# A change to a kernel

A Trainium2 kernel in Tile. Each change is traced through the code before it is run; then its result is given, and at the end why.

## The inputs

From the reference program:

~~~python
D_MODEL = 1024
BATCH = 1
SEQ = 1024
DEPTH = 1
CHUNK = 64
GMLP_BLOCK = 128
GMLP_GROUPS = 4
GMLP_WIDTH = D_MODEL
GMLP_GROUP_DIM = GMLP_WIDTH // GMLP_GROUPS
SB_HEADS = 16
SB_HEAD_DIM = 64
SB_WIDTH = SB_HEADS * SB_HEAD_DIM
SB_QBLOCK = 128
D_FF = 2816
N_BRANCHES = 2
D_IN = 2 * GMLP_WIDTH + 3 * SB_WIDTH + N_BRANCHES * D_MODEL
EPS = 1e-6
kernel_name = "hybrid_gmlp_stickbreaking_macaron_block"
_drawn_inputs = setup_inputs
def setup_inputs(seed: int = 0) -> dict:
    key = jax.random.key(seed)
    ks = jax.random.split(key, 24)
    f32 = jnp.float32
    def nrm(k, shape, fan_in):
        return jax.random.normal(k, shape, f32) * (fan_in ** -0.5)
    def gain(k, shape):
        return 1.0 + 0.05 * jax.random.normal(k, shape, f32)
    L = DEPTH
    return {
        "x": jax.random.normal(ks[0], (BATCH, SEQ, D_MODEL), f32),
        "ff1_norm": gain(ks[1], (L, D_MODEL)),
        "ff1_w_gate": nrm(ks[2], (L, D_MODEL, D_FF), D_MODEL),
        "ff1_w_up": nrm(ks[3], (L, D_MODEL, D_FF), D_MODEL),
        "ff1_w_down": nrm(ks[4], (L, D_FF, D_MODEL), D_FF),
        "mix_norm": gain(ks[5], (L, D_MODEL)),
        "w_in": nrm(ks[6], (L, D_MODEL, D_IN), D_MODEL),
        "b_gate": 0.05 * jax.random.normal(ks[7], (L, N_BRANCHES * D_MODEL), f32),
        "gmlp_ln_g": gain(ks[8], (L, GMLP_GROUPS, GMLP_GROUP_DIM)),
        "gmlp_ln_b": 0.05 * jax.random.normal(ks[9], (L, GMLP_GROUPS, GMLP_GROUP_DIM), f32),
        "gmlp_w_s": nrm(ks[10], (L, GMLP_GROUPS, GMLP_BLOCK, GMLP_BLOCK), GMLP_BLOCK),
        "gmlp_b_s": 1.0 + 0.1 * jax.random.normal(ks[11], (L, GMLP_GROUPS, GMLP_BLOCK), f32),
        "w_branch_a": nrm(ks[12], (L, GMLP_WIDTH, D_MODEL), GMLP_WIDTH),
        "w_branch_b": nrm(ks[13], (L, SB_WIDTH, D_MODEL), SB_WIDTH),
        "w_out": nrm(ks[14], (L, D_MODEL, D_MODEL), D_MODEL),
        "ff2_norm": gain(ks[15], (L, D_MODEL)),
        "ff2_w_gate": nrm(ks[16], (L, D_MODEL, D_FF), D_MODEL),
        "ff2_w_up": nrm(ks[17], (L, D_MODEL, D_FF), D_MODEL),
        "ff2_w_down": nrm(ks[18], (L, D_FF, D_MODEL), D_FF),
        "final_norm": gain(ks[19], (D_MODEL,)),
    }
def setup_inputs(seed=0):
    import zlib
    import numpy as np
    out = dict(_drawn_inputs(seed))
    spreads = {}
    factors = {'b_gate': 5.74, 'gmlp_ln_g': 4.546, 'gmlp_ln_b': 4.081, 'ff2_norm': 3.284}
    for name, (base, spread) in spreads.items():
        noise = np.random.default_rng([zlib.crc32(name.encode()), seed]).standard_normal(out[name].shape)
        drawn = base * np.exp(spread * noise) if base else spread * noise
        out[name] = __import__('jax').numpy.asarray(drawn.astype(out[name].dtype))
    for name, factor in factors.items():
        out[name] = (out[name] * factor).astype(out[name].dtype)
    return out
~~~

## The kernel

This version passes the check below. Parts that the changes do not touch are left out, as marked.

~~~python
from contextlib import ExitStack
import concourse.bass as bass
import concourse.tile as tile
from concourse import mybir
from concourse.masks import make_identity
F32 = mybir.dt.float32
F32R = mybir.dt.float32r
AF = mybir.ActivationFunctionType
ALU = mybir.AluOpType
PSUM = bass.MemoryType.PSUM
P = 128
S = 1024
D = 1024
DFF = 2816
NK = D // P
NT = S // P
HALF = 512
NHEAD = 16
HD = 64
EPS = 1e-6
XNB = 5
GAT = 4
KPB, BTB, WTB, DVB = 3, 6, 3, 4
FCH = 2
C_U, C_V, C_Q, C_K, C_VV, C_GA, C_GB = 0, 1024, 2048, 3072, 4096, 5120, 6144
class Kernel:
    def __init__(self, ctx, tc, a, out):
        self.tc, self.nc, self.a, self.out, self.ctx = tc, tc.nc, a, out, ctx
        pool = lambda name, bufs, **k: ctx.enter_context(tc.tile_pool(name=name, bufs=bufs, **k))
        self.dram = pool("dram", 1, space=bass.MemoryType.DRAM)
        self.const = pool("const", 1)
        self.hp = pool("hp", 4)
    def mixer_psum(self, tag, name):
        bufs = {"p0": 3, "p1": 2, "p2": 2, "p3": 1}[tag]
        return self.ps.tile([P, HALF], F32, tag=tag, bufs=bufs, name=name)
    def load_w(self, src, a, b, early=False):
        nc = self.nc
        raw = self.wp.tile([P, 1024], F32, tag="raw", bufs=2, name="raw")
        nc.sync.dma_start(out=raw.rearrange("p (a b) -> p a b", a=a), in_=src)
        wr = self.wp.tile([P, 2, 1024], F32R, tag="wr", bufs=3, name="wr")
        nc.scalar.copy(wr[:, 0, :], raw)
        (nc.gpsimd if early else nc.vector).tensor_tensor(wr[:, 1, :], raw, wr[:, 0, :].bitcast(F32), op=ALU.subtract)
        v = wr.rearrange("p t (a b) -> p t a b", a=a)
        return v[:, 0], v[:, 1]
    def load_cols(self, w, c0, kt0=0, nk=NK, n=P, early=False):
        src = w[kt0 * P:(kt0 + nk) * P, c0:c0 + n].rearrange("(k p) c -> p k c", p=P)
        return self.load_w(src, nk, n, early)
    def mm3(self, ps, lh, ll, rh, rl, first, last):
        mm = self.nc.tensor.matmul
        mm(ps, lhsT=lh, rhs=rh, start=first, stop=False)
        mm(ps, lhsT=lh, rhs=rl, start=False, stop=False)
        mm(ps, lhsT=ll, rhs=rh, start=False, stop=last)
    def split(self, hi, lo, src):
        self.nc.scalar.copy(hi, src)
        self.nc.vector.tensor_tensor(lo, src, hi.bitcast(F32), op=ALU.subtract)
    def proj_t(self, tag, wh, wl, half, rhs=None):
        ps = self.psum(tag, "pj")
        for k in range(NK):
            rh, rl = rhs(k, half) if rhs else (self.h[half][part][:, k, :] for part in range(2))
            self.mm3(ps, wh[:, k, :], wl[:, k, :], rh, rl, k == 0, k == NK - 1)
        return ps
    def proj_halves(self, *ws):
        ps = [self.psum("p0", "pj") for _ in ws]
        for q in range(2):
            qs = slice(q * 256, q * 256 + 256)
            for o, (wh, wl) in zip(ps, ws):
                for k in range(NK):
                    self.mm3(o[:, qs], wh[:, k, :], wl[:, k, :], *(self.h[0][part][:, k, qs] for part in range(2)), k == 0, k == NK - 1)
        return ps
    def utile(self, name, dt=F32, shape=(P, HALF)):
        return self.up.tile(list(shape), dt, tag="u", name=name)
    def gtile(self, name, dt=F32):
        return self.gp.tile([P, HALF], dt, tag="v", bufs=8, name=name)
    def rstd(self, x2):
        nc = self.nc
        ss = self.np_.tile([P, 2], F32, tag="ss", name="ss")
        sq = self.psum("p3", "sq")
        for i in range(2):
            nc.scalar.activation(sq, x2[i], AF.Square, accum_out=ss[:, i:i + 1])
        r = self.np_.tile([P, 2], F32, tag="rs", name="rs")
        nc.vector.tensor_scalar(r[:, 0:1], ss[:, 0:1], ss[:, 1:2], 1.0 / D, op0=ALU.add, op1=ALU.mult)
        nc.vector.tensor_scalar(r[:, 0:1], r[:, 0:1], EPS, None, op0=ALU.add)
        nc.gpsimd.tensor_tensor(r[:, 1:2], r[:, 0:1], self.neghalf, op=ALU.pow)
# ... lines 84 to 94 stand in the diff
    def gain(self, g):
        t = [self.utile("gain") for _ in range(2)]
        for i in range(2):
            self.nc.sync.dma_start(out=t[i], in_=g[i * HALF:(i + 1) * HALF].partition_broadcast(P))
# ... lines 99 to 111 stand in the diff
            self.split(o[0], o[1], ps.rearrange("p (k c) -> p k c", k=4))
    def form(self, pool, tag, bufs, src):
        f = pool.tile([P, 2, HALF], F32R, tag=tag, bufs=bufs, name=tag)
        self.split(f[:, 0, :], f[:, 1, :], src)
        return f
    def sums(self, tile, a11, a12, a21, a22):
        tt = self.nc.vector.tensor_tensor
        s1, s2, s3, s4 = (tile() for _ in range(4))
        tt(s1, a21, a22, op=ALU.add)
        tt(s2, s1, a11, op=ALU.subtract)
        tt(s3, a11, a21, op=ALU.subtract)
        tt(s4, a12, s2, op=ALU.subtract)
        return s1, s2, s3, s4
    def mm3f(self, ps, lh, ll, rh, rl, first, last):
        mm = self.nc.tensor.matmul
        mm(ps, lhsT=lh, rhs=rh, start=first, stop=False, skip_group_check=True)
# ... lines 128 to 140 stand in the diff
                nc.sync.dma_start(out=x, in_=xsrc[t * P:(t + 1) * P, :])
                return x
# ... lines 143 to 153 stand in the diff
                    for k in range(4):
# ... lines 155 to 234 stand in the diff
                        uhi, ulo = tile("act", 5), tile("act", 5)
                        tt(uhi, d, v, op=ALU.add)
                        product(d, s4, "B22", False)
                        tt(ulo, v, e, op=ALU.subtract)
                        lo = gated(glo, ulo)
# ... lines 240 to 343 stand in the diff
            half, c = t // 4, (t % 4) * P
            ps = self.psum(tags[t % 2], "pd")
            for k in range(FCH):
                ah, al = act[k, half]
                self.mm3(ps, ah[:, c:c + P], al[:, c:c + P], wds[i][0][:, k, :], wds[i][1][:, k, :], k == 0, k == FCH - 1)
            nc.vector.tensor_tensor(x[t][i], ps, x[t][i], op=ALU.add)
        if after is None:
            for i in range(2):
                for t in range(NT):
                    piece(t, i)
        else:
            for t in range(NT):
                for i in range(2):
                    piece(t, i)
                after(t)
    def attention(self, ap, ydram):
        nc, w_in = self.nc, self.a["w_in"][0]
        def proj_v(quad):
            units = [self.load_cols(w_in, C_VV + quad * 256, kt0, 4, 256) for kt0 in (0, 4)]
            vt = []
            for t in range(NT):
                half, c = t // 4, (t % 4) * P
                ps = self.psum("p1", "pv")
                for k in range(NK):
                    wh, wl = units[k // 4]
                    hh, hl = (self.h[half][part][:, k, c:c + P] for part in range(2))
                    self.mm3(ps[:, :256], hh, hl, wh[:, k % 4, :], wl[:, k % 4, :], k == 0, k == NK - 1)
                pool = ap if quad % 2 else self.gp
                v = pool.tile([P, 4, 2, HD], F32R, tag="v", bufs=8, name="v")
                self.split(v[:, :, 0, :], v[:, :, 1, :], ps[:, :256].rearrange("p (h d) -> p h d", h=4))
                vt.append(v)
            return vt
        def proj_qk(pair):
            lo, hi = slice(0, HD), slice(HD, P)
            kl = [ap.tile([P, S], F32R, tag="kl", bufs=3, name="kl") for _ in range(2)]
            q = [ap.tile([P, S], F32R, tag="q", bufs=3, name="q") for _ in range(2)]
            kh = [ap.tile([P, S], F32R, tag="kh", bufs=3, name="kh") for _ in range(2)]
            wh, wl = self.load_cols(w_in, C_Q + pair * P)
            for half in range(2):
                cs = slice(half * HALF, (half + 1) * HALF)
                ps = self.proj_t("p1", wh, wl, half)
                for e, (own, other) in enumerate(((lo, hi), (hi, lo))):
                    self.split(q[e][own, cs], q[e][other, cs], ps[own, :])
            wh, wl = self.load_cols(w_in, C_K + pair * P)
            for half in range(2):
                cs = slice(half * HALF, (half + 1) * HALF)
                ps = self.proj_t("p1", wh, wl, half)
                for e, (own, other) in enumerate(((lo, hi), (hi, lo))):
                    self.split(kh[e][own, cs], kl[e][own, cs], ps[own, :])
                    for k in (kh[e], kl[e]):
                        nc.sync.dma_start(out=k[other, cs].bitcast(F32), in_=k[own, cs].bitcast(F32))
            return [(q[e], kh[e], kl[e]) for e in range(2)]
        def head(hd, q, kh, kl, vt):
            hq, e = hd % 4, hd % 2
            own = slice(e * HD, e * HD + HD)
            other = slice(HD - e * HD, P - e * HD)
            for c in range(4):
                if c % 2 == 0:
                    av = self.psum("p3", "av")
                wts = []
                for b in (2 * c, 2 * c + 1):
                    kend = (b + 1) * P
                    kp = ap.tile([P, S], F32, tag="kp", bufs=KPB, name="kp")
                    bts = []
                    for s0 in range(0, kend, HALF):
                        n = min(HALF, kend - s0)
                        z = self.psum("p0", "z")
                        nc.tensor.matmul(z[:, :n], lhsT=q[:, b * P:(b + 1) * P], rhs=kh[:, s0:s0 + n], start=True, stop=False)
                        nc.tensor.matmul(z[:, :n], lhsT=q[:, b * P:(b + 1) * P], rhs=kl[:, s0:s0 + n], start=False, stop=True)
                        bt = ap.tile([P, HALF], F32, tag="bt", bufs=BTB, name="bt")
                        nc.scalar.activation(kp[:, s0:s0 + n], z[:, :n], AF.Sigmoid, scale=-(HD ** -0.5))
                        nc.scalar.activation(bt[:, :n], z[:, :n], AF.Sigmoid, scale=HD ** -0.5)
                        bts.append(bt)
                    dk = kp[:, b * P:kend]
                    db = bts[-1][:, (b % 4) * P:(b % 4 + 1) * P]
                    for d, fill in ((dk, 1.0), (db, 0.0)):
                        nc.gpsimd.affine_select(d, d, pattern=[[-1, P]], compare_op=ALU.is_gt, fill=fill, base=0, channel_multiplier=1)
                    rev = kp[:, 0:kend][:, ::-1]
                    nc.vector.tensor_tensor_scan(rev, rev, rev, 1.0, op0=ALU.mult, op1=ALU.bypass)
                    for i, bt in enumerate(bts):
                        n = min(HALF, kend - 1 - i * HALF)
                        eng = nc.vector if i == 1 and b >= DVB else nc.gpsimd
                        eng.tensor_tensor(bt[:, :n], bt[:, :n], kp[:, i * HALF + 1:i * HALF + 1 + n], op=ALU.mult)
                    wts.append(bts)
                ac = (c % 2) * 256
                for j0 in range(0, 2 * c + 2, 2):
                    diag = j0 == 2 * c
                    n = 384 if diag else 512
                    tr = self.psum("p2", "tr")
# ... lines 433 to 439 left out
                    wt = ap.tile([P, 2, HALF], F32R, tag="wt", bufs=WTB, name="wt")
                    self.split(wt[:, 0, :n], wt[:, 1, :n], tr[:, :n])
                    for jj in range(2):
                        lhs = vt[j0 + jj][:, hq].rearrange("p t d -> p (t d)")
                        o0 = P if diag and jj == 1 else 0
                        for part in range(2):
                            nc.tensor.matmul(
                                av[:, ac + o0:ac + 256], lhsT=lhs, rhs=wt[:, part, jj * 256:jj * 256 + 256 - o0],
                                start=j0 + jj + part == 0, stop=diag and jj == 1 and part == 1,
                            )
                if c % 2 == 1:
                    cs = slice((c // 2) * HALF, (c // 2 + 1) * HALF)
                    y = ap.tile([P, HALF], F32, tag="y", bufs=1, name="y")
                    nc.scalar.copy(y[own, :], av[other, :])
                    nc.vector.tensor_tensor(y[own, :], av[own, :], y[own, :], op=ALU.add)
                    nc.sync.dma_start(out=ydram[hd * HD:(hd + 1) * HD, cs], in_=y[own, :])
# ... lines 456 to 458 left out
        for pair in range(npair):
            for e in range(2):
                head(2 * pair + e, *qk[pair][e], vts[pair // 2])
            if pair % 2 == 1 and pair + 1 < npair:
                vts[pair // 2 + 1] = proj_v(pair // 2 + 1)
            if pair + 1 < npair:
                qk[pair + 1] = proj_qk(pair + 1)
    def gmlp(self, bs):
        nc, a, w_in = self.nc, self.a, self.a["w_in"][0]
        def uv_part(g):
# ... lines 469 to 473 left out
            for b in range(NT):
                if b == 4:
                    u_part(g, 0, ut)
                ps = self.psum("p1", "pv")
                half, c = b // 4, (b % 4) * P
                for k in range(NK):
                    wh, wl = units[k // 4]
                    hh, hl = (self.h[half][part][:, k, c:c + P] for part in range(2))
                    self.mm3(ps[:, :256], hh, hl, wh[:, k % 4, :], wl[:, k % 4, :], k == 0, k == NK - 1)
                vg = self.np_.tile([P, 256], F32, tag="xn", bufs=XNB, name="vg")
                nc.scalar.activation(vg, ps[:, :256], AF.Gelu)
                st = self.np_.tile([P, 6], F32, tag="st", bufs=2, name="st")
                nc.vector.bn_stats(st, vg)
                mv = self.np_.tile([P, 4], F32, tag="mv", bufs=2, name="mv")
                nc.vector.bn_aggr(mv[:, 0:2], st)
                nc.vector.tensor_scalar(mv[:, 2:3], mv[:, 1:2], EPS, None, op0=ALU.add)
                nc.gpsimd.tensor_tensor(mv[:, 3:4], mv[:, 2:3], self.neghalf, op=ALU.pow)
                nc.vector.tensor_scalar(vg, vg, mv[:, 0:1], mv[:, 3:4], op0=ALU.subtract, op1=ALU.mult)
                nc.vector.tensor_tensor(vg, vg, lg[:, 0, :], op=ALU.mult)
                nc.vector.tensor_tensor(vg, vg, lg[:, 1, :], op=ALU.add)
                v = self.utile("vl", F32R, (P, 2, 256))
                self.split(v[:, 0, :], v[:, 1, :], vg)
                vl.append(v)
            u_part(g, 1, ut)
            return vl, ut
        def u_part(g, i, ut):
            wh, wl = self.load_cols(w_in, C_U + g * 256 + i * P)
            for half in range(2):
                ps = self.proj_t("p0", wh, wl, half)
                ut[i, half] = self.utile("ut")
                nc.scalar.activation(ut[i, half], ps, AF.Gelu)
        def mixing(g):
            raw = self.np_.tile([P, P], F32, tag="xn", bufs=XNB, name="wsraw")
            nc.sync.dma_start(out=raw, in_=a["gmlp_w_s"][0, g])
            ps = self.psum("p2", "wst")
            nc.tensor.transpose(ps[:, :P], raw, self.ident)
            wt = self.utile("wm", F32R, (P, 2, P))
            self.split(wt[:, 0, :], wt[:, 1, :], ps[:, :P])
            nc.vector.memset(wt[64:P, :, 0:64].bitcast(F32), 0.0)
            return wt
        pa = {}
        for g in range(4):
            wm = mixing(g)
            vl, ut = uv_part(g)
            ya = {}
            for half in range(2):
                for i in range(2):
                    ps = self.psum("p2", "sm")
                    for b in range(4):
                        vh, vlo = (vl[half * 4 + b][:, part, i * P:(i + 1) * P] for part in range(2))
                        self.mm3(ps[:, b * P:(b + 1) * P], vh, vlo, wm[:, 0, :], wm[:, 1, :], True, True)
                    pv = ps.rearrange("p (b t) -> p b t", b=4)
                    nc.vector.tensor_tensor(pv, pv, bs[:, g:g + 1, :].broadcast_to([P, 4, P]), op=ALU.add)
                    nc.vector.tensor_tensor(ps, ps, ut[i, half], op=ALU.mult)
                    ya[i, half] = self.utile("yah", F32R), self.utile("yal", F32R)
                    self.split(*ya[i, half], ps)
            for c in range(2):
                wh, wl = self.load_cols(a["w_branch_a"][0], c * HALF, 2 * g, 2, HALF)
                for d in range(4 * c, 4 * c + 4):
                    ds = slice((d - 4 * c) * P, (d - 4 * c + 1) * P)
                    for half in range(2):
                        ps = self.psum("p0", "pa")
                        for i in range(2):
                            self.mm3(ps, wh[:, i, ds], wl[:, i, ds], *ya[i, half], i == 0, i == 1)
                        if g == 0:
                            pa[d, half] = self.utile("pa")
                            nc.vector.tensor_copy(pa[d, half], ps)
                        else:
                            nc.vector.tensor_tensor(pa[d, half], ps, pa[d, half], op=ALU.add)
        return pa
    def run(self):
        nc, tc, a, ctx = self.nc, self.tc, self.a, self.ctx
        self.ident = self.const.tile([P, P], F32, name="ident")
        make_identity(nc, self.ident)
        self.neghalf = self.const.tile([P, 1], F32, name="neghalf")
        nc.vector.memset(self.neghalf, -0.5)
        bgate = self.const.tile([P, 16], F32, name="bgate")
        xmid = self.dram.tile([S, D], F32, name="xmid")
        xres = self.dram.tile([S, D], F32, name="xres")
        ydram = self.dram.tile([D, S], F32, name="ydram")
# ... lines 554 to 563 stand in the diff
            pool = lambda name, bufs, **k: mixer.enter_context(tc.tile_pool(name=name, bufs=bufs, reuse_waits="tile", **k))
            self.wp, self.gp, self.ps = pool("wp", 3), pool("gp", 8), pool("ps", 2, space=PSUM)
# ... lines 566 to 574 stand in the diff
    def mixer(self, xmid, xres, ydram, bgate):
        nc, tc, a = self.nc, self.tc, self.a
        w_in = a["w_in"][0]
        nc.sync.dma_start(out=bgate, in_=a["b_gate"][0].rearrange("(c p) -> p c", p=P))
        with tc.tile_pool(name="attn", bufs=2, reuse_waits="tile") as ap:
            self.attention(ap, ydram)
        with tc.tile_pool(name="u2", bufs=42, reuse_waits="tile") as self.up, tc.tile_pool(name="np2", bufs=3, reuse_waits="tile") as self.np_:
            def gate(col, row, d, tag="p0", early=False):
                gh, gl = self.load_cols(w_in, col + d * P)
                out = []
                for half in range(2):
                    ps = self.proj_t(tag, gh, gl, half)
                    out.append(self.gtile("gate") if early else self.utile("gate"))
                    nc.scalar.activation(out[half], ps, AF.Sigmoid, bias=bgate[:, row + d:row + d + 1])
                return out
            ga = {d: gate(C_GA, 0, d, "p1", True) for d in range(GAT)}
            bs = self.utile("bs", F32, (P, 4, P))
            nc.sync.dma_start(out=bs.rearrange("p g t -> p (g t)"), in_=a["gmlp_b_s"][0].rearrange("g t -> (g t)").partition_broadcast(P))
            ma = self.gmlp(bs)
            for d in range(NK):
                g = ga.pop(d) if d in ga else gate(C_GA, 0, d, "p1", True)
                for half in range(2):
                    nc.vector.tensor_tensor(ma[d, half], ma[d, half], g[half], op=ALU.mult)
            gb = {}
            yb = [[], None]
            def load_y(k, half, hi, lo):
                raw = self.np_.tile([P, HALF], F32, tag="xn", bufs=XNB, name="yraw")
                nc.sync.dma_start(out=raw, in_=ydram[k * P:(k + 1) * P, half * HALF:(half + 1) * HALF])
                self.split(hi, lo, raw)
            for d in range(NK):
                gb[d, 0], gb[d, 1] = gate(C_GB, NK, d, "p0", d < NK // 2)
                yb[0].append((self.utile("ybh", F32R), self.utile("ybl", F32R)))
                load_y(d, 0, *yb[0][d])
            yb[1] = [self.hp.tile([P, NK, HALF], F32R, tag="h", name=f"yb{part}") for part in range(2)]
            for k in range(NK):
                load_y(k, 1, *(yb[1][part][:, k, :] for part in range(2)))
            yrhs = lambda k, half: yb[0][k] if half == 0 else (yb[1][part][:, k, :] for part in range(2))
            m = {}
            for d in range(NK):
                wh, wl = self.load_cols(a["w_branch_b"][0], d * P)
                for half in range(2):
                    ps = self.proj_t("p0", wh, wl, half, yrhs)
                    nc.vector.tensor_tensor(ps, ps, gb[d, half], op=ALU.mult)
                    nc.vector.tensor_tensor(ps, ps, ma[d, half], op=ALU.add)
                    mh, ml = self.utile("mh", F32R), (self.gtile if d < NK // 2 else self.utile)("ml", F32R)
                    self.split(mh, ml, ps)
                    m[d, half] = mh, ml
            x = [[None, None] for _ in range(NT)]
            for t in range(NT):
                for i in range(2):
                    x[t][i] = self.utile("x")
                    nc.sync.dma_start(out=x[t][i], in_=xmid[t * P:(t + 1) * P, i * HALF:(i + 1) * HALF])
            def after2(t):
                for i in range(2):
                    nc.sync.dma_start(out=xres[t * P:(t + 1) * P, i * HALF:(i + 1) * HALF], in_=x[t][i])
            for c0 in range(0, NK, FCH):
                wds = []
                for i in range(2):
                    wds.append(self.load_cols(a["w_out"][0], i * HALF, c0, FCH, HALF))
                act = {(k, half): m[c0 + k, half] for k in range(FCH) for half in range(2)}
                self.down(x, act, wds, after2 if c0 + FCH == NK else None, ("p1", "p1") if c0 + FCH == NK else ("p0", "p1"))
_INS = [
    "x", "ff1_norm", "ff1_w_gate", "ff1_w_up", "ff1_w_down", "mix_norm", "w_in", "b_gate", "gmlp_ln_g", "gmlp_ln_b",
    "gmlp_w_s", "gmlp_b_s", "w_branch_a", "w_branch_b", "w_out", "ff2_norm", "ff2_w_gate", "ff2_w_up", "ff2_w_down",
    "final_norm",
]
def kernel(**inputs):
    import numpy as np
    import concourse.bacc as bacc
    from concourse.bass_utils import run_bass_kernel_spmd
    nc = bacc.Bacc("TRN2", target_bir_lowering=False, num_devices=1)
    arrays, args = {}, {}
    for name in _INS:
        v = np.ascontiguousarray(inputs[name])
        arrays[f"in_{name}_dram"] = v
        args[name] = nc.dram_tensor(f"in_{name}_dram", v.shape, mybir.dt.from_np(v.dtype), kind="ExternalInput").ap()
    out = nc.dram_tensor("out_dram", (1, S, D), F32, kind="ExternalOutput").ap()
    with tile.TileContext(nc, schedule_with_timeline_sim=True) as tc, ExitStack() as ctx:
# ... lines 653 to 655 left out
~~~

## The check

Each version is built for the chip and then run in the instruction-level simulator with its race detector on. The run must end, and the outputs must be finite and agree with the reference within bounds. A version can fail by a data race, a semaphore race, a deadlock, NaN or inf, wrong values, a read of memory that it has not written, or a refusal by the build. The simulator fills memory that was never written with NaN and refuses most reads of bytes that still belong to an earlier tile. Tile gives a tile its slot at its first write; tiles of one tag take their slots in the order in which the code first writes them, while other ready work may be reordered; a deadlock over slots is found when the kernel is built. The race detector takes semaphore waits and drains, with what follows from them, as order. Queue order serves between TensorE's matmuls and transposes, except in the row-tile case below; on another engine it does not order a compute instruction's write after an earlier compute instruction's read, whatever the distance. It also counts as data races, when nothing orders them, two engines on one PSUM bank and 32-partition quadrant, reads included; two matmuls from different row tiles of one tiling mode into one bank and quadrant; and two Pool instructions in which different Q7 cores both read or both write the same 16 partitions, the cores being counted from each operand's start partition. A wait on an engine's compute instruction covers its earlier compute instructions. Most reads of SBUF or PSUM bytes last written under another tensor's name are refused, padding included.

## Change 1, to the kernel above

~~~diff
--- before.py
+++ after.py
@@ -84,11 +84,12 @@
         return r[:, 1:2]
     def normed(self, x, gain, tiles, offload):
         nc = self.nc
-        if offload:
-            nc.gpsimd.tensor_tensor(tiles[1], x[1], gain[1], op=ALU.mult)
+        far = [i for i in range(2) if i >= 2 - offload]
+        for i in far:
+            nc.gpsimd.tensor_tensor(tiles[i], x[i], gain[i], op=ALU.mult)
         r = self.rstd(x)
         for i in range(2):
-            if offload and i == 1:
+            if i in far:
                 nc.scalar.activation(tiles[i], tiles[i], AF.Copy, scale=r)
             else:
                 nc.vector.scalar_tensor_tensor(tiles[i], x[i], r, gain[i], op0=ALU.mult, op1=ALU.mult)
@@ -99,13 +100,13 @@
         return t
     def new_h(self):
         return [[self.hp.tile([P, NK, HALF], F32R, tag="h", name=f"h{half}{part}") for part in range(2)] for half in range(2)]
-    def norm_t(self, x, t, gain, h, split=True):
+    def norm_t(self, x, t, gain, h, offload=1):
         nc = self.nc
         half, c = t // 4, (t % 4) * P
         xns = [self.np_.tile([P, HALF], F32, tag="xn", bufs=XNB, name="xn") for _ in range(2)]
-        self.normed(x[t], gain, xns, split)
+        self.normed(x[t], gain, xns, offload)
         for i, xn in enumerate(xns):
-            ps = self.psum("p2" if split else ("p2", "p1")[i], "nt")
+            ps = self.psum("p2", "nt")
             for k in range(4):
                 nc.tensor.transpose(ps[:, k * P:(k + 1) * P], xn[:, k * P:(k + 1) * P], self.ident)
             o = [h[half][part][:, i * 4:i * 4 + 4, c:c + P] for part in range(2)]
@@ -128,13 +129,12 @@
         mm(ps, lhsT=lh, rhs=rl, start=False, stop=False, skip_group_check=True)
         mm(ps, lhsT=ll, rhs=rh, start=False, stop=last, skip_group_check=True)
     def right_forms(self, xsrc, gain_src, tp):
-        nc, tt = self.nc, self.nc.vector.tensor_tensor
+        nc, tt, pt = self.nc, self.nc.vector.tensor_tensor, self.nc.gpsimd.tensor_tensor
         names = ("B11", "B21", "T2", "T1", "T3", "T4", "B22")
         T = {n: (self.hp if i < 4 else tp).tile([P, 4, 2, HALF], F32R, tag="h", name=n) for i, n in enumerate(names)}
         with self.tc.tile_pool(name="pre", bufs=1, reuse_waits="tile") as pre:
             tmp = lambda tag, bufs: pre.tile([P, HALF], F32, tag=tag, bufs=bufs, name=tag)
             self.np_ = pre
-            xs = []
             gain = pre.tile([P, D], F32, tag="gain", name="gain")
             def load(t):
                 x = pre.tile([P, D], F32, tag="xr", bufs=2, name="xr")
@@ -143,11 +143,12 @@
             keep = {}
             nxt = load(0)
             nc.sync.dma_start(out=gain, in_=gain_src.partition_broadcast(P))
+            cut = lambda y: [y[:, i * HALF:(i + 1) * HALF] for i in range(2)]
+            r3 = lambda y: y.rearrange("p (k c) -> p k c", k=4)
             for t in range(NT):
                 x, nxt = nxt, load(t + 1) if t + 1 < NT else None
-                xn = [tmp("xn", 3) for _ in range(2)]
-                cut = lambda y: [y[:, i * HALF:(i + 1) * HALF] for i in range(2)]
-                self.normed(cut(x), cut(gain), xn, t >= 4)
+                xn = [tmp("xn", 4) for _ in range(2)]
+                self.normed(cut(x), cut(gain), xn, 0)
                 n = []
                 for i in range(2):
                     ps = self.psum("ps", "nt")
@@ -155,80 +156,83 @@
                         nc.tensor.transpose(ps[:, k * P:(k + 1) * P], xn[i][:, k * P:(k + 1) * P], self.ident)
                     n.append(ps)
                 c = (t % 4) * P
-                r3 = lambda y: y.rearrange("p (k c) -> p k c", k=4)
-                def put(name, src):
-                    o = T[name]
-                    self.split(o[:, :, 0, c:c + P], o[:, :, 1, c:c + P], r3(src))
+                def put(name, src, sub):
+                    hi, lo = T[name][:, :, 0, c:c + P], T[name][:, :, 1, c:c + P]
+                    nc.scalar.copy(hi, r3(src))
+                    sub(lo, r3(src), hi.bitcast(F32), op=ALU.subtract)
+                    return hi.bitcast(F32), lo.bitcast(F32)
                 if t < 4:
                     for i, name in enumerate(("B11", "B21")):
-                        put(name, n[i])
+                        hi, lo = put(name, n[i], tt)
                         keep[i, t] = tmp("keep", 8)
-                        nc.scalar.copy(keep[i, t], n[i])
+                        pt(r3(keep[i, t]), hi, lo, op=ALU.add)
                 else:
-                    t1, t2, t3, t4 = (tmp("t", 3) for _ in range(4))
+                    t1, t2, t3, t4 = (tmp("t", 4) for _ in range(4))
                     b12 = tmp("b12", 1)
                     tt(t1, n[0], keep[0, t - 4], op=ALU.subtract)
                     nc.scalar.copy(b12, n[0])
-                    put("T1", t1)
                     tt(t2, n[1], t1, op=ALU.subtract)
-                    put("T2", t2)
+                    put("T2", t2, tt)
+                    put("T1", t1, pt)
                     tt(t3, n[1], b12, op=ALU.subtract)
-                    put("T3", t3)
-                    put("B22", n[1])
+                    put("T3", t3, pt)
+                    put("B22", n[1], tt)
                     tt(t4, t2, keep[1, t - 4], op=ALU.subtract)
-                    put("T4", t4)
+                    put("T4", t4, pt)
         return T
     def ffn(self, xsrc, gain_src, wg, wu, wd, before, after):
         nc, tc, tt = self.nc, self.tc, self.nc.vector.tensor_tensor
-        nff, nj = DFF // P, DFF // P // 2
-        aform = {n: self.dram.tile([nj * P, HALF], F32, name=f"{self.stage}_{n}") for n in ("A11", "A12", "A22", "S1", "S2", "S3", "S4")}
-        t2dram = self.dram.tile([nj * P, HALF], F32, name=f"{self.stage}_t2")
+        nff, nj, nhead = DFF // P, DFF // P // 2, 4
+        scratch = {n: self.dram.tile([nj * P, D], F32, name=f"{self.stage}_{n}") for n in ("a11a12", "s2s1", "s3s4", "a22t4", "t2t1", "t3")}
+        def dst(n, j, i=None):
+            cs = slice(0, D) if i is None else slice(i * HALF, (i + 1) * HALF)
+            return scratch[n][j * P:(j + 1) * P, cs]
+        cut = lambda y: [y[:, i * HALF:(i + 1) * HALF] for i in range(2)]
         with ExitStack() as outer:
             fps = outer.enter_context(tc.tile_pool(name="fps", bufs=8, space=PSUM, reuse_waits="tile"))
             self.psum = lambda tag, name: fps.tile([P, HALF], F32, tag="ps", name=name)
             bp = outer.enter_context(tc.tile_pool(name="bp", bufs=1, reuse_waits="tile"))
+            rawt = lambda: bp.tile([P, D], F32, tag="raw", bufs=4, name="raw")
             with tc.tile_pool(name="tp", bufs=3, reuse_waits="tile") as tp:
                 T = self.right_forms(xsrc, gain_src, tp)
                 with tc.tile_pool(name="pa", bufs=1, reuse_waits="tile") as pa:
                     tile = lambda tag, bufs: pa.tile([P, HALF], F32, tag=tag, bufs=bufs, name=tag)
-                    def weights(f):
-                        raw = []
-                        for w in (wg, wu):
-                            r = bp.tile([P, D], F32, tag="raw", bufs=4, name="raw")
-                            nc.sync.dma_start(out=r.rearrange("p (k c) -> p k c", k=NK), in_=w[:, f * P:(f + 1) * P].rearrange("(k p) c -> p k c", p=P))
-                            raw += [r[:, :HALF], r[:, HALF:]]
-                        return raw
+                    def weights(w, f):
+                        r = rawt()
+                        nc.sync.dma_start(out=r.rearrange("p (k c) -> p k c", k=NK), in_=w[:, f * P:(f + 1) * P].rearrange("(k p) c -> p k c", p=P))
+                        return cut(r)
                     def product(ps, src, right, first, last=True):
                         f = self.form(bp, "wf", 8, src)
                         for k in range(4):
                             ks = slice(k * P, (k + 1) * P)
                             self.mm3f(ps, f[:, 0, ks], f[:, 1, ks], T[right][:, k, 0, :], T[right][:, k, 1, :], first and k == 0, last and k == 3)
                     def head(f):
-                        raw = weights(f)
+                        gate = weights(wg, f)
                         b, a = self.psum("ps", "pb"), self.psum("ps", "pa")
-                        product(b, raw[0], "B11", True)
-                        p1 = tile("pe", 4)
+                        product(b, gate[0], "B11", True)
+                        p1 = tile("pe", 3)
                         nc.scalar.copy(p1, b)
-                        product(a, raw[1], "B21", True)
+                        product(a, gate[1], "B21", True)
                         glo = tile("gs", 4)
                         tt(glo, a, p1, op=ALU.add)
-                        return raw, b, glo
+                        return gate, b, glo
                     def gated(g, u):
                         s = tile("gs", 4)
                         nc.scalar.activation(s, g, AF.Sigmoid)
                         nc.vector.scalar_tensor_tensor(s, g, 0.5, s, op0=ALU.mult, op1=ALU.mult)
                         tt(u, u, s, op=ALU.mult)
                         return u
-                    def tail(f, raw, b, glo):
-                        a11, a12, a21, a22 = raw
-                        s1, s2, s3, s4 = self.sums(lambda: tile("ws", 4), *raw)
+                    def tail(f, gate, b, glo):
+                        a11, a12 = weights(wg, f) if f < nhead else gate
+                        a21, a22 = weights(wu, f)
+                        s1, s2, s3, s4 = self.sums(lambda: tile("ws", 4), a11, a12, a21, a22)
                         product(b, s2, "T2", False)
-                        w = tile("pe", 4)
+                        w = tile("pe", 3)
                         nc.scalar.copy(w, b)
                         d = self.psum("ps", "pd")
                         product(d, s1, "T1", True)
                         product(b, s3, "T3", False)
-                        v = tile("pe", 4)
+                        v = tile("pe", 3)
                         nc.scalar.copy(v, b)
                         e = self.psum("ps", "pe")
                         product(e, a22, "T4", True)
@@ -240,104 +244,96 @@
                         ghi = tile("gs", 4)
                         tt(ghi, d, w, op=ALU.add)
                         return lo, gated(ghi, uhi)
-                    heads = {f: head(f) for f in range(2)}
+                    def pairs():
+                        return [pa.tile([P, D], F32, tag="as", bufs=3, name="as") for _ in range(2)]
+                    def left_sums(j, a11, a12, a21, a22):
+                        s21, s34 = pairs()
+                        self.sums(iter((s21[:, HALF:], s21[:, :HALF], s34[:, :HALF], s34[:, HALF:])).__next__, a11, a12, a21, a22)
+                        for n, i, y in (("a11a12", 0, a11), ("a11a12", 1, a12), ("a22t4", 0, a22), ("s2s1", None, s21), ("s3s4", None, s34)):
+                            nc.sync.dma_start(out=dst(n, j, i), in_=y)
+                    def right_sums(j):
+                        r = [rawt() for _ in range(2)]
+                        for i in range(2):
+                            nc.sync.dma_start(out=r[i], in_=wd[(2 * j + i) * P:(2 * j + i + 1) * P, :])
+                        (b11, b12), (b21, b22) = cut(r[0]), cut(r[1])
+                        t21, t34 = pairs()
+                        (t2, t1), (t3, t4) = cut(t21), cut(t34)
+                        tt(t1, b12, b11, op=ALU.subtract)
+                        tt(t2, b22, t1, op=ALU.subtract)
+                        tt(t3, b22, b12, op=ALU.subtract)
+                        tt(t4, t2, b21, op=ALU.subtract)
+                        for n, i, y in (("t2t1", None, t21), ("t3", 0, t3), ("a22t4", 1, t4)):
+                            nc.sync.dma_start(out=dst(n, j, i), in_=y)
+                    heads = {f: head(f) for f in range(nhead)}
                     for f in range(nff):
-                        out = tail(f, *heads.pop(f))
+                        out = tail(f, *(heads.pop(f) if f in heads else head(f)))
                         if f % 2 == 0:
                             even = out
+                            right_sums(f // 2)
                         else:
-                            j = f // 2
-                            blocks = dict(zip(("A11", "A12", "A21", "A22"), (even[0], out[0], even[1], out[1])))
-                            blocks |= zip(("S1", "S2", "S3", "S4"), self.sums(lambda: tile("as", 3), *blocks.values()))
-                            for n, dst in aform.items():
-                                nc.sync.dma_start(out=dst[j * P:(j + 1) * P, :], in_=blocks[n])
-                        if f + 2 < nff:
-                            heads[f + 2] = head(f + 2)
+                            left_sums(f // 2, even[0], out[0], even[1], out[1])
             with tc.tile_pool(name="pb", bufs=1, reuse_waits="tile") as pb:
                 self.np_ = pb
                 x = [pb.tile([P, D], F32, tag="x", bufs=NT, name="x") for _ in range(NT)]
                 xh = lambda t, i: x[t][:, i * HALF:(i + 1) * HALF]
-                cut = lambda y: [y[:, i * HALF:(i + 1) * HALF] for i in range(2)]
-                wdq = lambda j, r, c: wd[(2 * j + r) * P:(2 * j + r + 1) * P, c * HALF:(c + 1) * HALF]
-                af = lambda n, j: aform[n][j * P:(j + 1) * P, :]
-                def pair(*srcs):
-                    r = bp.tile([P, D], F32, tag="raw", bufs=4, name="raw")
-                    for i, src in enumerate(srcs):
-                        nc.sync.dma_start(out=r[:, i * HALF:(i + 1) * HALF], in_=src)
+                def pair(src):
+                    r = rawt() if len(src) == 1 else pb.tile([P, D], F32, tag="rw", bufs=3, name="rw")
+                    for i, y in enumerate(src):
+                        o = r if len(src) == 1 else r[:, i * HALF:(i + 1) * HALF]
+                        nc.sync.dma_start(out=o if len(y.shape) == 2 else o.rearrange("p (r c) -> p r c", r=2), in_=y)
                     return cut(r)
-                def one(src):
-                    r = pb.tile([P, HALF], F32, tag="rw", bufs=3, name="rw")
-                    nc.sync.dma_start(out=r, in_=src)
-                    return r
                 def pform(j, src):
                     return self.form(bp, "wf", 8, src) if j % 2 == 0 else self.form(pb, "pf", 8, src)
                 def step(fl, fr, bank, t, first, last):
                     ts = slice(t * P, (t + 1) * P)
                     self.mm3f(bank, fl[:, 0, ts], fl[:, 1, ts], fr[:, 0, :], fr[:, 1, :], first, last)
                 banks = lambda: [self.psum("ps", "pd") for _ in range(4)]
-                wt = lambda: pb.tile([P, HALF], F32, tag="wt", bufs=3, name="wt")
+                def two(left, right, A, B, fresh):
+                    for j in range(nj):
+                        (la, lb), (ra, rb) = pair(left(j)), pair(right(j))
+                        fs = [pform(j, y) for y in (la, ra, lb, rb)]
+                        for t in range(4):
+                            step(fs[0], fs[1], A[t], t, j == 0 and "A" in fresh, j == nj - 1)
+                            step(fs[2], fs[3], B[t], t, j == 0 and "B" in fresh, j == nj - 1)
                 A, B = banks(), banks()
-                for j in range(nj):
-                    la, lb = pair(af("A11", j), af("A12", j))
-                    ra, rb = pair(wdq(j, 0, 0), wdq(j, 1, 0))
-                    fs = [pform(j, y) for y in (la, ra, lb, rb)]
-                    for t in range(4):
-                        step(fs[0], fs[1], A[t], t, j == 0, j == nj - 1)
-                        step(fs[2], fs[3], B[t], t, j == 0, j == nj - 1)
+                col1 = lambda j: wd[2 * j * P:(2 * j + 2) * P, :HALF].rearrange("(r p) c -> p r c", r=2)
+                two(lambda j: [dst("a11a12", j)], lambda j: [col1(j)], A, B, "AB")
                 for t in range(NT):
                     nc.sync.dma_start(out=x[t], in_=xsrc[t * P:(t + 1) * P, :])
                 for t in range(4):
                     tt(xh(t, 0), A[t], xh(t, 0), op=ALU.add)
                     tt(xh(t, 0), B[t], xh(t, 0), op=ALU.add)
                 B = banks()
-                for j in range(nj):
-                    la, lb = pair(af("S2", j), af("S1", j))
-                    b11, b12 = pair(wdq(j, 0, 0), wdq(j, 0, 1))
-                    b22 = one(wdq(j, 1, 1))
-                    t1, t2 = wt(), wt()
-                    tt(t1, b12, b11, op=ALU.subtract)
-                    tt(t2, b22, t1, op=ALU.subtract)
-                    nc.sync.dma_start(out=t2dram[j * P:(j + 1) * P, :], in_=t2)
-                    fs = [pform(j, y) for y in (la, t2, lb, t1)]
-                    for t in range(4):
-                        step(fs[0], fs[1], A[t], t, False, j == nj - 1)
-                        step(fs[2], fs[3], B[t], t, j == 0, j == nj - 1)
+                two(lambda j: [dst("s2s1", j)], lambda j: [dst("t2t1", j)], A, B, "B")
                 for t in range(4):
                     tt(xh(t, 1), A[t], xh(t, 1), op=ALU.add)
                     tt(xh(t + 4, 1), B[t], xh(t + 4, 1), op=ALU.add)
-                for j in range(nj):
-                    la, lb = pair(af("S3", j), af("S4", j))
-                    b12, b22 = pair(wdq(j, 0, 1), wdq(j, 1, 1))
-                    t3 = wt()
-                    tt(t3, b22, b12, op=ALU.subtract)
-                    fs = [pform(j, y) for y in (la, t3, lb, b22)]
-                    for t in range(4):
-                        step(fs[0], fs[1], A[t], t, False, j == nj - 1)
-                        step(fs[2], fs[3], B[t], t, False, j == nj - 1)
+                b22 = lambda j: wd[(2 * j + 1) * P:(2 * j + 2) * P, HALF:]
+                two(lambda j: [dst("s3s4", j)], lambda j: [dst("t3", j, 0), b22(j)], A, B, "")
                 gain = pb.tile([P, D], F32, tag="gain", name="gain")
                 nc.sync.dma_start(out=gain, in_=before.partition_broadcast(P))
                 for t in range(4):
                     tt(xh(t, 1), B[t], xh(t, 1), op=ALU.add)
-                    tt(xh(t + 4, 0), A[t], xh(t + 4, 0), op=ALU.add)
-                    tt(xh(t + 4, 1), A[t], xh(t + 4, 1), op=ALU.add)
-                    after(t, cut(x[t]), cut(gain))
-                A = banks()
-                late = 5
-                fs = {}
-                for j in range(nj):
-                    la, t2 = pair(af("A22", j), t2dram[j * P:(j + 1) * P, :])
-                    b21 = one(wdq(j, 1, 0))
-                    t4 = wt()
-                    tt(t4, t2, b21, op=ALU.subtract)
-                    fs[j] = [pform(j, y) for y in (la, t4)]
-                    if j < nj - late:
-                        for t in range(4):
-                            step(*fs[j], A[t], t, j == 0, False)
+                old, A, fs = A, banks(), {}
+                def last(js, ts, load=True):
+                    for j in js:
+                        if load:
+                            fs[j] = [pform(j, y) for y in pair([dst("a22t4", j)])]
+                        for t in ts:
+                            step(*fs[j], A[t], t, j == 0, j == nj - 1)
+                last(range(3), range(4))
                 for t in range(4):
-                    for j in range(nj - late, nj):
-                        step(*fs[j], A[t], t, False, j == nj - 1)
+                    tt(xh(t + 4, 0), old[t], xh(t + 4, 0), op=ALU.add)
+                    tt(xh(t + 4, 1), old[t], xh(t + 4, 1), op=ALU.add)
+                after(0, cut(x[0]), cut(gain), 2)
+                after(1, cut(x[1]), cut(gain), 2)
+                last(range(3, 6), range(4))
+                after(2, cut(x[2]), cut(gain), 2)
+                after(3, cut(x[3]), cut(gain), 2)
+                for t in range(4):
+                    last(range(6, nj), [t], t == 0)
                     tt(xh(t + 4, 0), xh(t + 4, 0), A[t], op=ALU.subtract)
-                    after(t + 4, cut(x[t + 4]), cut(gain))
+                    after(t + 4, cut(x[t + 4]), cut(gain), 1)
     def down(self, x, act, wds, after=None, tags=("p0", "p1")):
         nc = self.nc
         def piece(t, i):
@@ -554,10 +550,10 @@
         w_in = a["w_in"][0]
         self.stage = "f1"
         hm = self.new_h()
-        def after(t, x, gain):
+        def after(t, x, gain, offload):
             for i in range(2):
                 nc.sync.dma_start(out=xmid[t * P:(t + 1) * P, i * HALF:(i + 1) * HALF], in_=x[i])
-            self.norm_t({t: x}, t, gain, hm)
+            self.norm_t({t: x}, t, gain, hm, offload)
         self.ffn(a["x"][0], a["ff1_norm"][0], a["ff1_w_gate"][0], a["ff1_w_up"][0], a["ff1_w_down"][0], a["mix_norm"][0], after)
         self.h = hm
         with ExitStack() as mixer:
@@ -566,9 +562,9 @@
             self.psum = self.mixer_psum
             self.mixer(xmid, xres, ydram, bgate)
         self.stage = "f2"
-        def after3(t, x, gain):
+        def after3(t, x, gain, offload):
             xo = [self.np_.tile([P, HALF], F32, tag="xn", bufs=XNB, name="xo") for _ in range(2)]
-            self.normed(x, gain, xo, True)
+            self.normed(x, gain, xo, offload)
             for i in range(2):
                 nc.sync.dma_start(out=self.out[0, t * P:(t + 1) * P, i * HALF:(i + 1) * HALF], in_=xo[i])
         self.ffn(xres, a["ff2_norm"][0], a["ff2_w_gate"][0], a["ff2_w_up"][0], a["ff2_w_down"][0], a["final_norm"], after3)
~~~

### Trace

1. The diff, hunk by hunk.
- `normed`/`norm_t`: `offload` becomes a count. `far` halves go through Pool then ScalarE. The PSUM tag is always "p2", and the ffn `psum` ignores tags.
- `right_forms`: `xn` goes 3 to 4 and `t` 3 to 4. `put` takes its subtract engine. `keep` is rebuilt on Pool from hi+lo. T2 is put before T1.
- `ffn` scratch: six DRAM tensors, [1408,1024] each.
- `weights` loads one matrix. `pe` goes 4 to 3, and `gs` stays 4. `nhead = 4` heads are issued first, and `tail` reloads gate weights for f < 4.
- `left_sums`/`right_sums`: `as` is [P,D] with 3 bufs, and the wd sums move into the first phase.
- `pb` phase: `two`, `pair` and `last` replace the loops. `rw` becomes [P,D], and `wt` goes away.
- `after`/`after3` take `offload`.

2. `normed`. With offload 0, `i >= 2` is never true, so `far` is empty. With 1, `far = [1]`, and with 2, `[0, 1]`. Every far tile is written by `nc.gpsimd.tensor_tensor(tiles[i], x[i], gain[i], op=ALU.mult)` before `AF.Copy, scale=r` reads it. All Pool operands (x, gain, xn) are in SBUF. This is sound.

3. Pool operands in `put`. Could `pt` receive PSUM? The `pt` calls are T1 (src t1), T3 (t3) and T4 (t4), all tiles of `pre` in SBUF. B22 and B11/B21 take `n[i]` from PSUM and use `tt`, which is VectorE. `pt(r3(keep[i, t]), hi, lo, op=ALU.add)` reads T slices in SBUF. In that call `keep` has shape [P,4,128], as do hi and lo. The PSUM rule holds.

4. Space in `right_forms`, in bytes per partition. hp is 4×16384 = 65536, and tp 3×16384 = 49152. bp is raw 16384 + wf 32768 = 49152. pre is gain 4096 + xr 8192 + xn 8192 + keep 16384 + t 8192 + b12 2048 = 47104. The small tiles are ss and rs at 32 each, ident 512, neghalf 32 and bgate 64, in all 672. The total is 211616 against about 208 KiB (224 less 16 KiB, the usable size the Trainium skill's SBUF page gives). It fits with about 1,200 over.

5. Space in `pa`. 65536 + 49152 + 49152 = 163840. pe 6144, gs 8192, ws 8192, act 10240 and as 12288 make 45056. Together with 608 for const, the total is 209504, which fits. In `pb`: 114688 + x 32768 + rw 12288 + pf 32768 + gain 4096 + xn 10240 + 64 + 608 = 207520, which fits.

6. `right_forms` slots. The first writes of "t" per trip are t1, t2, t3, t4 in four slots. At t = 4 all are fresh. At t = 5, t1 needs a freed slot, such as that of the old t1, whose readers (t2, put T1) do not depend on the new trip. `keep` has 8 tiles for 4×2 trips, each written once. T2 and T1 both have slots of their own in hp. No cycle appears here.

7. `head(f)` four times. Each head writes b (a bank kept), p1 (`pe`), a (a bank freed after glo) and glo. Do the banks suffice? Four b's are kept out of 8, leaving four. Tail 0 needs d and e, so banks suffice. `pe`: p1 is dead once `tt(glo, a, p1, op=ALU.add)` has run, and three slots rotate. raw: each gate tile is last read by the two `form` splits, since `tail` reloads with `weights(wg, f) if f < nhead`.

8. Tag "gs". `tile = lambda tag, bufs: pa.tile([P, HALF], F32, tag=tag, bufs=bufs, name=tag)`, and every use says `tile("gs", 4)`. The writes in code order are these:
- head(0): glo0 takes slot 0
- head(1): glo1 takes slot 1
- head(2): glo2 takes slot 2
- head(3): glo3 takes slot 3
- tail(0), at `lo = gated(glo, ulo)`: s needs a fifth slot.

Can any of the four be free by then? glo0 is read by `nc.scalar.activation(s, g, AF.Sigmoid)`, which is the very write that needs the slot. It is read again by `scalar_tensor_tensor(s, g, 0.5, s, ...)`, which needs s. So glo0's release comes after s has been written. glo1, glo2 and glo3 are read only in tails 1, 2 and 3. Each of those first writes of s comes after tail 0's s in the same tag's order.

9. Could reordering rescue it? A later tail's `gated` needs a new s too, so none of the four glo tiles has a reader that avoids a "gs" slot. Slots of one tag also go out in code order. Does anything before s0 read glo0 for the last time? Between the head and `gated`, `tail` works on b, w, d, v, e, uhi and ulo only; `tt(ulo, v, e, ...)` does not touch glo. So the cycle is closed: s waits for a slot, the slot waits for glo0's last reader, and that reader waits for s. In the earlier version, two heads held two slots, leaving two for s and ghi, so the same order could proceed.

10. Remaining phase, briefly. `as`: s21, s34, t21 and t34 rotate through three slots and each is freed by its DMA. A new tile needs at most one old pair's DMA to end. `right_sums` gives T1 = b12−b11, T2 = b22−T1, T3 = b22−b12 and T4 = T2−b21, as the old `pb` loops did. The stores put t2 in the left half and t1 in the right half of "t2t1", matching S2, S1 in "s2s1". "a22t4" receives a22 at i = 0 and t4 at i = 1, and both halves are read by `last`.

11. PSUM in `pb`. The new A banks reuse B's, which are freed by `tt(xh(t, 1), B[t], ...)`. The norms after `old` is drained use the old four. In `last(range(6, nj), ...)`, j = 6, 8, 10 hold six wf forms and j = 7, 9 hold four pf forms, each within eight. The start flags fire only at j == 0. Nothing here fails.

12. Weighing. The one fault found is the "gs" cycle in the first `ffn`, at tail(0). It involves no timing: four long-lived glo tiles fill four slots, and the next tile of the tag is needed to free any of them. Space and operand legality passed, so no earlier refusal is expected. The forecast is that the build reports a deadlock over slots while scheduling.

Verdict before the run: it deadlocks (chance of passing: 3 in 100).

### Result

The version deadlocked.

~~~text
DeadlockException: Deadlock detected!
Tile gs_662 (needed by I-663, InstActivation from kernel.py::221) is waiting for a slot of tag 'gs' (without tag= or offset=, a tile's tag is its name) of pool 'pa' (bufs=4); all of that tag's slots are held by gs_449, gs_487, gs_525, gs_563.
Tile pe_863 (needed by I-864, InstTensorCopy from kernel.py::236) is waiting for a slot of tag 'pe' (without tag= or offset=, a tile's tag is its name) of pool 'pa' (bufs=3); all of that tag's slots are held by pe_592, pe_712, pe_830.
Tile raw_1185 (needed by I-1187, InstDMACopy from kernel.py::257) is waiting for a slot of tag 'raw' (without tag= or offset=, a tile's tag is its name) of pool 'bp' (bufs=4); all of that tag's slots are held by raw_1079, raw_1184, raw_910, raw_911.
Tile pb_1043 (needed by I-1048, InstMatmult from kernel.py::128) is waiting for a slot of tag 'ps' of pool 'fps' (bufs=8); all of that tag's slots are held by pb_491, pb_529, pd_594, pd_714, pd_832, pd_952, pe_865, pe_985.
Tile wf_1140 (needed by I-1141, InstTensorCopy from kernel.py::54) is waiting for a slot of tag 'wf' (without tag= or offset=, a tile's tag is its name) of pool 'bp' (bufs=8); all of that tag's slots are held by wf_1004, wf_1045, wf_1062, wf_1089, wf_1107, wf_1122, wf_884, wf_968.
If the tiles on a line above must be live at the same time, raise bufs= for their tag or give some of them another tag.
  line 648, in kernel: with tile.TileContext(nc, schedule_with_timeline_sim=True) as tc, ExitStack() as ctx:
~~~

## Trying a fix

Steps 8 and 9 found this: gs_449, gs_487, gs_525 and gs_563 are the four glo tiles, and gs_662 is tail(0)'s s. The pe, raw, ps and wf lines queue behind it. The four kept heads need a fifth "gs" slot.

~~~diff
--- before.py
+++ after.py
@@ -214,9 +214,9 @@
                         nc.scalar.copy(p1, b)
                         product(a, gate[1], "B21", True)
-                        glo = tile("gs", 4)
+                        glo = tile("gs", 5)
                         tt(glo, a, p1, op=ALU.add)
                         return gate, b, glo
                     def gated(g, u):
-                        s = tile("gs", 4)
+                        s = tile("gs", 5)
                         nc.scalar.activation(s, g, AF.Sigmoid)
                         nc.vector.scalar_tensor_tensor(s, g, 0.5, s, op0=ALU.mult, op1=ALU.mult)
@@ -242,5 +242,5 @@
                         tt(ulo, v, e, op=ALU.subtract)
                         lo = gated(glo, ulo)
-                        ghi = tile("gs", 4)
+                        ghi = tile("gs", 5)
                         tt(ghi, d, w, op=ALU.add)
                         return lo, gated(ghi, uhi)
~~~

The fifth slot takes s, glo0 is then read for the last time, and ghi and its s reuse the slots of glo0 and the first s. Run in code order, the other tags need no more than their slots. The fifth buffer adds 2048 bytes, so the phase reaches 211552 of about 208 KiB, below the 211616 of right_forms. A race or a refusal hidden by the deadlock remains possible. Chance of passing: 85 in 100.

The patched version passed the check.

The run confirms that five "gs" slots end the deadlock, and that the space fits and the deadlock hid no second fault that the check finds; the patched version was not run on a chip. The patch cures the fault for the check and adds no ordering. All four early heads stay; the price is 2048 bytes per partition, which leaves about 1,280 under the limit of step 4. The three edited lines share one tag, and no run tested them singly.

## Why change 1 failed

The deciding rule comes from the check's description: a tile gets its slot at its first write, and the tiles of one tag are first written in code order. When every slot of the tag is held by a tile that must still be read by the waiting write, or by work that has to come after that write, none of them can come free.

Before the change, the loop issued `head(f + 2)` only after a tail, so at most two `glo` tiles were live when a tail began.

On a chip. The build stops while the instructions are being ordered, so no program exists and nothing reaches a chip.

The trace in hindsight. The forecast was right, and steps 8 and 9 decided it before the run. The word "only" in step 9 is too strong: before `gated`, `tail` also works on the weights and on `s1` to `s4`, but none of that reads `glo0`, so the cycle stands. The byte totals of steps 4 and 5 recount to 211616, 209504 and 207520. The patched version passes with the lines of steps 6, 10 and 11 unchanged, so their findings on "t", "as" and the PSUM banks hold for the check, and three "pe" slots suffice, as step 7 held.

To carry over. When a change issues more work ahead, as from two heads to four, count the tiles of each tag that stay live across it and add those the first consumer must write before it releases any. Then re-add the pool space if `bufs` must grow.
